# A change to a kernel

A Trainium2 kernel in Tile. Each change is traced through the code before it is run; then its result is given, and at the end why.

## The inputs

From the reference program:

~~~python
D_MODEL = 1024
BATCH = 1
SEQ = 1024
DEPTH = 1
N_META = 16
HEAD_DIM = 64
SWA_Q_HEADS = D_MODEL // (2 * HEAD_DIM)
SWA_KV_HEADS = max(SWA_Q_HEADS // 4, 1)
SWA_GROUP = SWA_Q_HEADS // SWA_KV_HEADS
FOX_HEADS = D_MODEL // (2 * HEAD_DIM)
SWA_Q_W = SWA_Q_HEADS * HEAD_DIM
SWA_KV_W = SWA_KV_HEADS * HEAD_DIM
FOX_W = FOX_HEADS * HEAD_DIM
D_MIX = SWA_Q_W + FOX_W
OFF_QA = SWA_Q_W
OFF_KA = OFF_QA + SWA_KV_W
OFF_VA = OFF_KA + SWA_KV_W
OFF_QB = OFF_VA + FOX_W
OFF_KB = OFF_QB + FOX_W
OFF_VB = OFF_KB + FOX_W
D_PROJ = OFF_VB + FOX_HEADS
WINDOW = 128
BLOCK = 128
N_BUCKETS = 32
MAX_DISTANCE = 128
D_FF = -(-8 * D_MODEL // (3 * 256)) * 256
EPS = 1e-6
NEG_INF = -1e30
kernel_name = "hymba_swa_sink_fox_t5bias_sandwich"
_drawn_inputs = setup_inputs
def setup_inputs(seed: int = 0) -> dict:
    key = jax.random.key(seed)
    ks = jax.random.split(key, 14)
    f32 = jnp.float32
    gain = lambda k: 1.0 + 0.05 * jax.random.normal(k, (DEPTH, D_MODEL), f32)
    return {
        "x": jax.random.normal(ks[0], (BATCH, SEQ, D_MODEL), f32),
        "meta_tokens": jax.random.normal(ks[1], (N_META, D_MODEL), f32),
        "rel_bias": 0.5 * jax.random.normal(ks[2], (N_BUCKETS, SWA_Q_HEADS), f32),
        "ln_pre_mix": gain(ks[3]),
        "ln_post_mix": gain(ks[4]),
        "ln_pre_ffn": gain(ks[5]),
        "ln_post_ffn": gain(ks[6]),
        "w_in": jax.random.normal(ks[7], (DEPTH, D_MODEL, D_PROJ), f32) * D_MODEL ** -0.5,
        "b_forget": jax.random.uniform(ks[8], (DEPTH, FOX_HEADS), f32, minval=1.0, maxval=5.0),
        "sinks": 0.5 * jax.random.normal(ks[9], (DEPTH, SWA_Q_HEADS), f32),
        "w_out": jax.random.normal(ks[10], (DEPTH, D_MIX, D_MODEL), f32) * D_MIX ** -0.5,
        "w_gate_up": jax.random.normal(ks[11], (DEPTH, D_MODEL, 2 * D_FF), f32) * D_MODEL ** -0.5,
        "w_down": jax.random.normal(ks[12], (DEPTH, D_FF, D_MODEL), f32) * D_FF ** -0.5,
    }
def setup_inputs(seed=0):
    import zlib
    import numpy as np
    out = dict(_drawn_inputs(seed))
    spreads = {}
    factors = {'sinks': 8.0}
    for name, (base, spread) in spreads.items():
        noise = np.random.default_rng([zlib.crc32(name.encode()), seed]).standard_normal(out[name].shape)
        drawn = base * np.exp(spread * noise) if base else spread * noise
        out[name] = __import__('jax').numpy.asarray(drawn.astype(out[name].dtype))
    for name, factor in factors.items():
        out[name] = (out[name] * factor).astype(out[name].dtype)
    return out
~~~

## The kernel

This version passes the check below. Parts that the changes do not touch are left out, as marked.

~~~python
import itertools
import math
from collections import deque
from contextlib import ExitStack
import numpy as np
import concourse.bass as bass
import concourse.tile as tile
from concourse import mybir
from concourse.masks import make_identity
from concourse._compat import with_exitstack
F32 = mybir.dt.float32
F32R = mybir.dt.float32r
# ... lines 13 to 16 left out
DRAM = bass.MemoryType.DRAM
P = 128
D = 1024
# ... lines 20 to 23 left out
NK = D // P
NT = SEQ // P
DFF = 2816
NF = DFF // P
NP = NF // 2
HALF = 512
# ... lines 30 to 83 left out
def hymba_kernel(ctx, tc, x, meta, rel_bias, g_pre_mix, g_post_mix, g_pre_ffn, g_post_ffn,
# ... lines 85 to 98 left out
    pe, act, dve, pool, sp = [Pinned(e, n) for e, n in (
        (nc.tensor, "pe"), (nc.scalar, "act"), (nc.vector, "dve"), (nc.gpsimd, "pool"), (nc.sync, "sp"))]
# ... lines 101 to 106 left out
    def split(src, hi, lo, hi_src=None):
        act.copy(hi, src if hi_src is None else hi_src)
        dve.tensor_tensor(lo, src, f(hi), op=ALU.subtract)
    def split_weights(src, hi, lo, n=1, lo_eng=None):
        m = src.shape[1] // n
        for i in range(n):
            c = slice(i * m, (i + 1) * m)
            pool.tensor_scalar(hi[:, c], src[:, c], 1.0, 1.0, op0=ALU.mult, op1=ALU.mult)
            (lo_eng or dve).tensor_tensor(lo[:, c], src[:, c], f(hi[:, c]), op=ALU.subtract)
    dram = ctx.enter_context(tc.tile_pool(name="dram", bufs=1, space=DRAM))
    cp = ctx.enter_context(tc.tile_pool(name="consts", bufs=1, side="left"))
    ws = ctx.enter_context(tc.tile_pool(name="wstage", bufs=1, side="right"))
    def raw_tile(name, shape=(P, NK, P)):
        return ws.tile(list(shape), F32, name=name, tag="raw", bufs=3)
# ... lines 121 to 128 left out
    bias_dram = dram.tile([8, P, VROW], F32, name="bias_dram")
    cum_dram = dram.tile([8, L], F32, name="cum_dram")
    mix_dram = dram.tile([D, SEQ], F32, name="mix_dram")
    h1_dram = dram.tile([SEQ, D], F32, name="h1_dram")
    act_dram = {n: [dram.tile([P, HALF], F32, name=f"act{n}_{i}") for i in range(NP)] for n in ("11", "12", "22", "1", "2", "3", "4")}
    down_dram = {n: [dram.tile([P, HALF], F32, name=f"down{n}_{i}") for i in range(NP)] for n in ("1", "2", "3", "4")}
    def rstd_of(ss, pl, name):
        v = pl.tile([P, 1], F32, name=name + "v", tag="rsv", bufs=4)
        r = pl.tile([P, 1], F32, name=name + "r", tag="rsr", bufs=4)
        pool.tensor_scalar(v, ss, 1.0 / D, EPS, op0=ALU.mult, op1=ALU.add)
# ... lines 139 to 155 left out
    def ps(tag, name, shape=(P, 512)):
        tag, n = {"S": ("X", 5), "T": ("X", 5), "O": ("O", 1), "G": ("G", 2)}[tag]
# ... lines 158 to 162 left out
    def load_in(later=False):
        c0 = w_order[len(w_ready)]
        raw = raw_tile(f"wi{c0}")
        sp.dma_start(raw, w_in[0, :, c0:c0 + P].rearrange("(k p) c -> p k c", p=P))
        if c0 == 640:
            both = ap_.tile([P, 2, NK, P], F32R, name="wva", tag="v", bufs=2)
            hi, lo = both[:, 0], both[:, 1]
# ... lines 170 to 173 left out
        if later:
            return (lambda: pool.tensor_scalar(hi, raw, 1.0, 1.0, op0=ALU.mult, op1=ALU.mult),
                    lambda eng: eng.tensor_tensor(lo, raw, f(hi), op=ALU.subtract))
# ... lines 177 to 183 left out
    def load_x(t, pl, tag, bufs=3):
# ... lines 185 to 213 left out
    for half in range(2):
        pb = ps("S", f"pgain{half}")
# ... lines 216 to 219 left out
    def split_bias():
# ... lines 221 to 224 left out
        dve.tensor_tensor(tabr[SEL_LO:], tabx[SEL_LO:], f(tabr[SEL_LO:]), op=ALU.subtract)
    def bias_vector(h, engines):
        vec = ap_.tile([P, VROW], F32, name=f"vec{h}", tag="qs", bufs=4)
        for s0, s1 in ((0, 336), (336, VL)):
            pb = ps("S", f"pb{h}{s0}")[:, :s1 - s0]
# ... lines 230 to 233 left out
    def norm_sums(t):
        n, xt = NM if t < 0 else P, xt_of[t]
        hn = ap_.tile([P, D], F32, name=f"hn{t}", tag="P", bufs=4)
# ... lines 237 to 240 left out
        pool.tensor_scalar(v[:n], ss[:n], 1.0 / D, EPS, op0=ALU.mult, op1=ALU.add)
# ... lines 242 to 260 left out
    def project(dst, w, c0, n):
        hi, lo = w
        for k in range(NK):
# ... lines 264 to 268 left out
            yield 3 * n * PE_NS
    def q_tiles(name):
        return [ap_.tile([P, SEQ], F32R, name=f"qs{name}{e}", tag="qs", bufs=4) for e in "eo"]
    def q_chunk(w, qs, c, name):
        g = ps("G", f"pq{name}{c}")
        yield from project(g, w, NM + c * 512, 512)
        cs = slice(c * 512, (c + 1) * 512)
        for e in range(2):
            h, l = slice(e * 64, e * 64 + 64), slice(64 - e * 64, 128 - e * 64)
            act.mul(qs[e][h, cs], g[h], 0.125)
            dve.scalar_tensor_tensor(qs[e][l, cs], g[h], 0.125, f(qs[e][h, cs]), op0=ALU.mult, op1=ALU.subtract)
    def v_chunk(w, vt, vm, i, name):
        c0, n = CHUNKS[i]
        g = ps("G", f"pv{name}{i}")
        yield from project(g[:, :n], w, c0, n)
        st = ap_.tile([P, 384], F32, name=f"vst{name}{i}", tag="vst", bufs=1)
        act.copy(st[:, :n], g[:, :n])
        def transposes():
            off = 0
            if i == 0:
# ... lines 289 to 291 left out
                for r in (0, 32):
                    act.copy(vm[r:r + NM, :, 0:64], src)
                    dve.tensor_tensor(vm[r:r + NM, :, 64:128], src, f(vm[0:NM, :, 0:64]), op=ALU.subtract)
# ... lines 295 to 304 left out
    def ka_chunk(w, i):
        c0, n = CHUNKS[i]
        g = ps("G", f"pka{i}")
        yield from project(g[:, :n], w, c0, n)
        for e in range(2):
# ... lines 310 to 312 left out
            if i == 0:
                m = g[h, 0:NM].unsqueeze(1).broadcast_to([64, NT, NM])
                act.copy(kda[e][h, :, 0:NM], m)
                dve.tensor_tensor(kla[e][h, :, 0:NM], m, f(kda[e][h, :, 0:NM]), op=ALU.subtract)
# ... lines 317 to 324 left out
    def run(g):
        for _ in g:
            pass
    ready_tiles = [0]
    def first_chunks():
        for i, tiles in enumerate((1, 4, 7)):
            yield tiles
            if i < 2:
                yield from v_chunk(wv, va, vma, i, "a")
            if i == 1:
                yield from q_chunk(wq, qs_of[0], 0, "a0")
            yield from ka_chunk(wk, i)
            if i == 2:
                yield from v_chunk(wv, va, vma, i, "a")
                yield from q_chunk(wq, qs_of[0], 1, "a0")
# ... lines 340 to 351 left out
    def warm_up(n):
        w = ps("S", f"warm{len(warm)}", (P, 4, P))
# ... lines 354 to 403 left out
    dve.tensor_tensor(wf[:, :, 8:16], wf_raw, f(wf[:, :, 0:8]), op=ALU.subtract)
# ... lines 405 to 407 left out
    def fill_step():
        while queue:
            label, g, held = queue[0]
            got = held.pop() if held else next(g, None)
            if got is None:
                queue.popleft()
                done.add(label)
# ... lines 415 to 433 left out
    def fill_q(c):
        if c >= 2:
            yield f"att{c - 2}"
        w = take_w(c * P)
        qs_of[c] = q_tiles(f"a{c}")
        for i in range(2):
            yield from q_chunk(w, qs_of[c], i, f"a{c}")
    def fill_gates():
        fT = ap_.tile([16, L], F32, name="fT", tag="cum", bufs=2)
        for i in range(3):
            c0, n = CHUNKS[i]
            g = ps("G", f"pf{i}")
            for k in range(NK):
                pe.matmul(g[0:16, :n], wf[:, k, :], hnh[:, k, c0:c0 + n], start=k == 0, stop=False)
                pe.matmul(g[0:16, :n], wf[:, k, :], hnl[:, k, c0:c0 + n], start=False, stop=k == NK - 1)
                yield 2 * n * PE_NS
# ... lines 450 to 452 left out
    def fill_gates2():
# ... lines 454 to 461 left out
        for r, t in ((slice(0, NM), slice(0, 1)), (slice(0, P), slice(1, 9))):
            dve.tensor_copy(z[r, t], tp[r, t, 0:8])
            dve.tensor_tensor(z[r, t], tp[r, t, 8:16], z[r, t], op=ALU.add)
        yield 9 * TR_NS
        dve.tensor_tensor(z, z, bfb.unsqueeze(1).broadcast_to([P, 9, 8]), op=ALU.add)
# ... lines 467 to 470 left out
        dve.tensor_scalar(w1, e1, 2.0, None, op0=ALU.add)
# ... lines 472 to 474 left out
        dve.tensor_scalar(a1, w2, 2.0 / 17, 2.0 / 15, op0=ALU.mult, op1=ALU.add)
        for d in (13, 11, 9, 7, 5, 3, 1):
            dve.tensor_tensor(a1, a1, w2, op=ALU.mult)
            dve.tensor_scalar(a1, a1, 2.0 / d, None, op0=ALU.add)
        dve.tensor_tensor(a1, a1, w1, op=ALU.mult)
        dve.tensor_scalar(z, z, 0.0, None, op0=ALU.max)
        dve.tensor_tensor(a1, a1, z, op=ALU.add)
        gate["a1"] = a1
    def fill_gates3():
        a1 = gate["a1"]
        spT = ap_.tile([8, L], F32, name="spT", tag="cum", bufs=2)
        for i, ts_ in enumerate(((0, 1, 2, 3), (4, 5, 6, 7), (8,))):
# ... lines 487 to 494 left out
            yield len(ts_) * TR_NS
        dve.tensor_tensor_scan(spT, spT, spT, 0.0, op0=ALU.add, op1=ALU.bypass)
# ... lines 497 to 499 left out
    def fill_v():
# ... lines 501 to 503 left out
        for i in range(3):
            yield from v_chunk(wv, vt, vm, i, "b0")
    def fill_pair(p):
        if p == 0:
            vt, vm = early_v
        else:
# ... lines 510 to 512 left out
            for i in range(3):
                yield from v_chunk(wv, vt, vm, i, f"b{p}")
                if i == 1:
                    yield f"att{p + 2}"
        wq = take_w(768 + p * P)
        qs = q_tiles(f"b{p}")
        yield from q_chunk(wq, qs, 0, f"b{p}")
# ... lines 520 to 522 left out
        yield "att1" if p == 0 else f"att{p + 3}e"
        for i in range(3):
            c0, n = CHUNKS[i]
            g = ps("G", f"pk{p}{i}")
            yield from project(g[:, :n], wk, c0, n)
            cs = slice(c0, c0 + n)
            for e in range(2):
                h, o = slice(e * 64, e * 64 + 64), slice(64 - e * 64, 128 - e * 64)
                act.copy(kd[e][h, cs], g[h, :n])
                dve.tensor_tensor(kl[e][h, cs], g[h, :n], f(kd[e][h, cs]), op=ALU.subtract)
# ... lines 533 to 535 left out
        yield from q_chunk(wq, qs, 1, f"b{p}")
        flush()
        ops_of[p] = vt, vm, qs, kd, kl
    def o_out(o, cols, half_shape, mix, mcols, e, name):
# ... lines 540 to 542 left out
        dve.tensor_tensor(mcols(mix, h), cols(o, h), tmp[h], op=ALU.add)
# ... lines 544 to 554 left out
        def __init__(self, cost, emit, after, gives=None, latency=0.0, before=None):
# ... lines 556 to 564 left out
    class Window:
# ... lines 566 to 573 left out
        def scores(self):
# ... lines 575 to 578 left out
            self.p = pt_ = ap_.tile([P, 4, BW], F32, name=f"P{c}{u}", tag="P", bufs=4)
            mx, ls, nm, es = [ap_.tile([P, 2, 2], F32, name=f"{x}{c}{u}", tag=x, bufs=4) for x in ("mx", "ls", "nm", "es")]
            nsb = nsink[:, 2 * c:2 * c + 2].unsqueeze(1).broadcast_to([P, 2, 2])
            def row(j, e):
                b = 2 * u + j
                c0, w = (0, WSLOT) if b == 0 else (WSLOT * (b - 1) + NM, BW)
                s = ps("S", f"s{c}{b}{e}")
# ... lines 586 to 588 left out
                dve.tensor_tensor_reduce(
                    out=pt_[:, 2 * j + e, BW - w:], in0=s[:, :w], in1=bt[:, e, BW:] if b == 0 else bt[:, e, 0:BW],
                    scale=1.0, scalar=NEG, op0=ALU.add, op1=ALU.max, accum_out=mx[:, j, e:e + 1])
# ... lines 592 to 597 left out
                if e == 1 and j == 1:
                    dve.tensor_tensor(es, nm, nsb, op=ALU.subtract)
                    act.activation(es, es, AF.Exp)
                    dve.tensor_tensor(ls, ls, es, op=ALU.add)
# ... lines 602 to 608 left out
        def outputs(self):
# ... lines 610 to 614 left out
            def t_meta():
# ... lines 616 to 620 left out
                dve.tensor_tensor(pm[32:32 + NM], tm, f(pm[0:NM]), op=ALU.subtract)
# ... lines 622 to 652 left out
    class Forget:
# ... lines 654 to 663 left out
        def scores(self):
# ... lines 665 to 671 left out
            def block(i):
# ... lines 673 to 686 left out
                def add_max(c0, c1, s, s0, bias):
                    dve.tensor_tensor_reduce(
                        out=st["p"][:, c0:c1], in0=s[:, c0 - s0:c1 - s0], in1=bias, scale=1.0, scalar=NEG,
                        op0=ALU.add, op1=ALU.max, accum_out=st["mx"][:, st["n"]:st["n"] + 1])
                    st["n"] += 1
                def chunk(c0, c1):
                    if c0 == 0:
                        begin()
                    s = ps("S", f"sf{name}{i}_{c0}")
# ... lines 696 to 717 left out
        def outputs(self):
# ... lines 719 to 726 left out
            def t_meta():
# ... lines 728 to 731 left out
                dve.tensor_tensor(pm[32:32 + NM, 0:256], tp[0:NM, 0:256], f(pm[0:NM, 0:256]), op=ALU.subtract)
# ... lines 733 to 797 left out
    def load_rows(w, r, pl, tag, bufs, name, eng=0):
        raw = raw_tile(f"r{name}", (P, D))
# ... lines 800 to 804 left out
    def down_parts(dst, acts, ws_, t, half):
# ... lines 806 to 808 left out
        for i, ((ah, al), (wh, wl)) in enumerate(zip(acts, ws_)):
# ... lines 810 to 812 left out
            if i % 2 and i < n - 1:
                yield
    def down(*a):
        for _ in down_parts(*a):
            pass
    def rows_to_y(name, acts, wos, tiles, first, cost):
        for t in tiles:
            for half in range(2):
# ... lines 821 to 823 left out
                if first:
                    act.copy(ys, g)
                else:
                    dve.tensor_tensor(ys, g, ys, op=ALU.add)
                yield cost
# ... lines 829 to 832 left out
        raw = raw_tile(f"r{name}", (P, D))
# ... lines 834 to 848 left out
    def load_out_3():
        w2 = load_wo(2)
        both = ap_.tile([P, 2, D], F32R, name="mab", tag="v", bufs=2)
        m2 = load_parts(mix_dram, 2, both[:, 0], both[:, 1], "ma2")
# ... lines 853 to 856 left out
        raw = raw_tile(f"mb{ch}{c}", (P, 512))
# ... lines 858 to 867 left out
    def post_norm(t):
        y = y_of[t]
        dve.scalar_tensor_tensor(y, y, r_of[t], gpost[0], op0=ALU.mult, op1=ALU.mult)
        dve.tensor_tensor(y, y, xt_of[t], op=ALU.add)
        sp.dma_start(h1_dram[t * P:(t + 1) * P, :], y)
    def early_norm(t):
        square_sum(t, "ry", junk[0])
        yield
        post_norm(t)
        yield
        square_sum(t, "rh", junk[0])
        yield
    junk = []
    def fox_and_norm(*a):
        norms = deque()
        for i, cost in enumerate(rows_to_y(*a)):
            yield cost
# ... lines 885 to 903 left out
            load_x(t, ws, "raw")
        junk.append(raw_tile("junk", (P, D)))
        return [m4, m5, m6, (mix7[0][:, 0], mix7[0][:, 1])]
    units = [Window(c, u) for c in range(4) for u in range(4)]
    for p in range(3):
        units += [Forget(p, e, j) for e in range(2) for j in range(4)]
    units += [Forget(3, e, j) for jj in (0, 2) for e in range(2) for j in (jj, jj + 1)]
    done.add("q0")
    enqueue("q1", fill_q(1))
    enqueue("gates1", fill_gates())
    enqueue("q2", fill_q(2))
    enqueue("gates2", fill_gates2())
    enqueue("v0", fill_v())
    enqueue("q3", fill_q(3))
    enqueue("gates", fill_gates3())
    for p in range(4):
        enqueue(f"p{p}", fill_pair(p))
    def begin_unit(un):
        if un.label == "p0":
            need("gates")
        need(un.label)
        un.prepare()
        return un.scores()
    pinned.add("pe")
    credit[0] = FILL_FIRST
    fill()
    play([], begin_unit(units[0]), FILL_RATE0)
    for i, un in enumerate(units):
        nxt = begin_unit(units[i + 1]) if i + 1 < len(units) else []
        if isinstance(un, Forget) and (un.p, un.e, un.j) == (2, 1, 2):
            out_a = load_out_1(0)
        if yp is None and "p3" in done:
            hn_st.close()
            wap, wa_st = open_pool("wo", "right")
            yp, y_st = open_pool("y", "right")
            y_of.extend(yp.tile([P, D], F32, name=f"y{t}") for t in range(NT))
            ma, wa = load_out_2()
            enqueue("A", rows_to_y("pya", out_a[0] + ma, out_a[1] + wa, range(NT), True, 6 * 512 * PE_NS))
            mb, wb = load_out_3()
            mc, wc = load_out_1(3)
            enqueue("B", rows_to_y("pyb", mb + mc, wb + wc, range(NT), False, 6 * 512 * PE_NS))
        play(un.outputs(), nxt, un.rate())
        if isinstance(un, Window):
            if un.u == 3:
                done.add(f"att{un.c}")
        elif un.p < 3:
            if un.j == 3:
                done.add(f"att{un.p + 4}" + ("" if un.e else "e"))
        elif (un.e, un.j) == (1, 1):
            m0 = load_out_fox()
            enqueue("C", rows_to_y("pyc", m0[2:], wos_b[2:], range(4), False, 6 * 512 * PE_NS))
            enqueue("D", fox_and_norm("pyd", m0[:2], wos_b[:2], range(4), False, 6 * 512 * PE_NS))
    need("D")
    pinned.clear()
    psA.close()
    att_st.close()
    gup, gu_st = open_pool("gu", "left")
    h2p, h2_st = open_pool("hn2", "left")
    b_op = {n: [h2p.tile([P, 4, HALF], F32R, name=f"b{n}{x}") for x in "hl"] for n in ("11", "21", "22")}
    t3l = h2p.tile([P, 4, HALF], F32R, name="bt3l")
    snp, snap_st = open_pool("snap", "left")
    bp, b_st = open_pool("bst", "left")
    gfb = bp.tile([P, D], F32, name="gfb", tag="gfb", bufs=1)
    sp.dma_start(gfb, g_pre_ffn[0].partition_broadcast(P))
    psB_st = ExitStack()
    psB = psB_st.enter_context(tc.tile_pool(name="psB", bufs=1, space=PSUM, reuse_waits="tile"))
    def half_out(t, half):
        g = psB.tile([P, 512], F32, name=f"pz{t}{half}", tag="G", bufs=6)
        yield from down_parts(g, mh, wos_b, t - 4, half)
        ys = y_of[t][:, half * 512:half * 512 + 512]
        yield lambda: dve.tensor_tensor(ys, g, ys, op=ALU.add)
    for t in range(2, NT, 2):
        pair = h2p.tile([P, 2, D], F32, name=f"xt{t}", tag="late", bufs=3)
        for i in range(2):
            xt_of[t + i] = pair[:, i]
            sp.dma_start(xt_of[t + i], x[0, (t + i) * P:(t + i + 1) * P, :])
    def second_norm(t):
        y = y_of[t]
        dve.scalar_tensor_tensor(y, y, r_of[t], gfb, op0=ALU.mult, op1=ALU.mult)
    def halves(t):
# ... lines 984 to 996 stand in the diff
        for j in range(4):
            pe.transpose(tp[:, j, :], src[:, j * P:(j + 1) * P], ident)
        cs = slice(t % 4 * P, (t % 4 + 1) * P)
        hi, lo = [x[:, :, cs] for x in b_op[n]]
# ... lines 1001 to 1007 stand in the diff
        if home == "o":
            o_n[0] += 1
            if o_n[0] % 4 == 0:
                return mix71.rearrange("p a (k c) -> p a k c", k=4)
            return opp.tile([P, 2, 4, P], F32R, name=name, tag="op", bufs=3)
        pl, tag = (gup, "gu") if home == "g" else (ws, "whl")
        return pl.tile([P, 2, 4, P], F32R, name=name, tag=tag, bufs=4)
    def load_gu(f_, x):
        raw = raw_tile(f"wg{'gu'[x]}{f_}")
        c0 = x * DFF + f_ * P
        sp.dma_start(raw, w_gate_up[0, :, c0:c0 + P].rearrange("(k p) c -> p k c", p=P))
        return raw
    a_op = {}
    def split_op(f_, n, src, eng=None):
        o = a_op[f_, n] = op_tile(f"a{n}_{f_}")
        if eng is pool:
            pool.tensor_scalar(o[:, 0], src, 1.0, 1.0, op0=ALU.mult, op1=ALU.mult)
        else:
            act.copy(o[:, 0], src)
        dve.tensor_tensor(o[:, 1], src, f(o[:, 0]), op=ALU.subtract)
    def prepare_gate(f_, eng):
        raw = load_gu(f_, 0)
        def parts():
            for n, k in (("11", 0), ("12", 4)):
                split_op(f_, n, raw[:, k:k + 4], eng)
                yield
        return parts()
    def combos(f_, homes):
        g, u = load_gu(f_, 0), load_gu(f_, 1)
        a11, a12, a21, a22 = g[:, 0:4], g[:, 4:8], u[:, 0:4], u[:, 4:8]
        c1, c2 = [homes(f"cw{f_}{i}") for i in range(2)]
        s1, s2, s3, s4 = c1[:, 0], c1[:, 1], c2[:, 0], c2[:, 1]
        blocks_of[f_] = {"11": a11, "12": a12, "22": a22, "s1": s1, "s2": s2, "s3": s3, "s4": s4}
        def first():
            pool.tensor_tensor(s1, a21, a22, op=ALU.add)
            pool.tensor_tensor(s2, s1, a11, op=ALU.subtract)
        def second():
            pool.tensor_tensor(s3, a11, a21, op=ALU.subtract)
            pool.tensor_tensor(s4, a12, s2, op=ALU.subtract)
        return first, second
    blocks_of = {}
    def cw_tile(name):
        return fp.tile([P, 2, 4, P], F32, name=name, tag="cw", bufs=2)
    def split_block(f_, n):
        split_op(f_, n, blocks_of[f_][n])
    def product(dst, f_, an, bn, fresh, last, part=None):
        (bh, bl), a = b_op[bn], a_op[f_, an]
        for k in range(4) if part is None else range(2 * part, 2 * part + 2):
            pe.matmul(dst, a[:, 0, k], bh[:, k], start=fresh and k == 0, stop=False, skip_group_check=True)
            pe.matmul(dst, a[:, 0, k], bl[:, k], start=False, stop=False, skip_group_check=True)
            pe.matmul(dst, a[:, 1, k], bh[:, k], start=False, stop=last and k == 3, skip_group_check=True)
# ... lines 1059 to 1066 stand in the diff
            for part in range(2):
                product(b, f_, an, bn, True, i == 3, part)
                if part == 0:
                    yield None
# ... lines 1071 to 1081 stand in the diff
                yield from half_out(t, half)
        for f_ in SNAP + tuple(f_ for f_ in range(N_AHEAD) if f_ not in SNAP):
            yield from first_products(f_)
    work = blocks()
    follow = []
    def unit(n=1):
        for _ in range(n):
            got = next(work, None)
            for x in follow:
                x()
            follow[:] = [got] if got else []
    def first_sum(t):
        if 2 <= t < NT:
# ... lines 1095 to 1101 stand in the diff
            square_sum(n + 1, "rh", junk[0])
        unit(2)
        second_norm(n)
        if n:
            transposes(halves(n - 1)[0], "11", n - 1)
        unit()
        if n:
            transposes(halves(n - 1)[1], "21", n - 1)
        unit()
        post_norm(n + 2)
        first_sum(n + 3)
        if gate:
            run(gate)
    third = {}
    for n in range(4, 10):
        gate = prepare_gate(preps[n], act) if n in preps else None
        if n < 7:
            square_sum(n + 1, "rh", junk[0])
        if n == 6:
            b_op["t2"], b_op["t4"] = [[wap.tile([P, 4, HALF], F32R, name=f"bt{i}{x}", tag="wo", bufs=4) for x in "hl"]
                                      for i in (2, 4)]
            t1h, t1l, t3h = [h2p.tile([P, 4, HALF], F32R, name=f"b{x}", tag="late", bufs=3) for x in ("t1h", "t1l", "t3h")]
            b_op["t1"], b_op["t3"] = (t1h, t1l), (t3h, t3l)
        if n >= 6:
            late = rows_of[n - 2]
            transposes(late["t3"], "t3", n - 2, third[n - 2])
        if n < NT:
            second_norm(n)
        if 5 <= n < 9:
            first, second, third[n - 1] = combine_rows(n - 1)
            first()
        if n == 4:
            transposes(halves(3)[0], "11", 3)
        unit()
        if n >= 6:
            transposes(late["t1"], "t1", n - 2, (lambda: post_norm(n + 2)) if n + 2 < NT else lambda: None)
        elif n == 5:
            transposes(halves(4)[1], "22", 4, lambda: post_norm(7))
        else:
            post_norm(6)
        unit()
        if n == 4:
            transposes(halves(3)[1], "21", 3)
        elif 6 <= n < 9:
            transposes(halves(n - 1)[1], "22", n - 1)
        first_sum(n + 3)
        if 5 <= n < 9:
            second()
        if n == 7:
            early = iter((raw_tile("cw00", (P, 2, 4, P)), bp.tile([P, 2, 4, P], F32, name="cw01", tag="gfb", bufs=1)))
            pending = combos(0, lambda name: next(early))
            pending[0]()
        elif n == 8:
            pending[1]()
# ... lines 1156 to 1165 stand in the diff
    for n in ("s1", "s2", "s4", "s3", "22"):
        split_block(0, n)
    b_st.close()
    y_st.close()
    fp, f_st = open_pool("ffn", "right")
    opp, op_st = open_pool("op", "left")
    s_of, p5_of = {}, {}
    def s_tile(f_, c):
        s_of[f_, c] = fp.tile([P, HALF], F32, name=f"s{f_}{c}", tag="s", bufs=6)
        return s_of[f_, c]
    def after(f_, n):
        b1, b2, b3 = [banks.get((f_, i)) for i in (1, 2, 3)]
        p1 = p1_of.get(f_)
        def read(to, b):
            if p1 is None:
                act.copy(to, b)
            else:
                dve.tensor_tensor(to, b, p1, op=ALU.add)
        if n == 1:
            act.copy(s_tile(f_, 0), b1)
        elif n == 5:
            p5_of[f_] = fp.tile([P, HALF], F32, name=f"p5_{f_}", tag="p5", bufs=2)
            read(p5_of[f_], b2)
        elif n == 6:
            read(s_tile(f_, 1), b1)
        elif n in (2, 3):
            s = s_of[f_, n - 2]
            dve.tensor_tensor(s, b3 if n == 2 else b2, s, op=ALU.add)
            act.activation(s, s, AF.Silu)
        elif n == 7:
            dve.tensor_tensor(p5_of[f_], b1, p5_of[f_], op=ALU.add)
        else:
            if p1 is not None:
                dve.tensor_tensor(p1, b1, p1, op=ALU.add)
            dve.tensor_tensor(s_of[f_, 0], b1 if p1 is None else p1, s_of[f_, 0], op=ALU.mult)
            dve.tensor_tensor(s_of[f_, 1], p5_of[f_], s_of[f_, 1], op=ALU.mult)
    recipe = {1: (1, "11", "11", True, False), 5: (2, "s1", "t1", True, False), 6: (1, "s2", "t2", False, False),
              2: (3, "12", "21", True, True), 7: (1, "s3", "t3", False, False), 3: (2, "s4", "22", False, True),
              4: (1, "22", "t4", False, True)}
    def multiply(f_, n, beside=lambda: None):
        i, an, bn, fresh, last = recipe[n]
        if n == 6 and f_ in SNAP:
            banks[f_, 1], fresh = bank(f"q4_{f_}"), True
        if (f_, i) not in banks:
            banks[f_, i] = bank(f"q{i}_{f_}", "T" if i == 2 and f_ < 2 else "G")
        product(banks[f_, i], f_, an, bn, fresh, last)
        if f_ >= N_AHEAD:
            beside()
        after(f_, n)
        if f_ < N_AHEAD:
            beside()
    def combined(name, tag, op, a, b):
        r = fp.tile([P, HALF], F32, name=name, tag=tag, bufs=2)
        pool.tensor_tensor(r, a, b, op=op)
        return r
    def store_acts(i):
        a11, a21, a12, a22 = [s_of[2 * i + j, c] for j in range(2) for c in range(2)]
        for n, x in (("11", a11), ("12", a12), ("22", a22)):
            sp.dma_start(act_dram[n][i], x)
        s1 = combined(f"s1_{i}", "S", ALU.add, a21, a22)
        sp.dma_start(act_dram["1"][i], s1)
        s2 = combined(f"s2_{i}", "S", ALU.subtract, s1, a11)
        sp.dma_start(act_dram["2"][i], s2)
        pool.tensor_tensor(a21, a11, a21, op=ALU.subtract)
        sp.dma_start(act_dram["3"][i], a21)
        s4 = combined(f"s4_{i}", "S", ALU.subtract, a12, s2)
        sp.dma_start(act_dram["4"][i], s4)
    def store_down(i):
        r = fp.tile([P, 2, 2, HALF], F32, name=f"rd{i}", tag="rd", bufs=1)
        sp.dma_start(r, w_down[0, 2 * i * P:2 * (i + 1) * P, :].rearrange("(j p) (h c) -> p j h c", p=P, h=2))
        (b11, b12), (b21, b22) = [[r[:, j, h] for h in range(2)] for j in range(2)]
        pool.tensor_tensor(b22, b22, b12, op=ALU.subtract)
        pool.tensor_tensor(b12, b12, b11, op=ALU.subtract)
        pool.tensor_tensor(b11, b22, b11, op=ALU.add)
        pool.tensor_tensor(b21, b21, b11, op=ALU.subtract)
        for n, x in (("1", b12), ("2", b11), ("3", b22), ("4", b21)):
            sp.dma_start(down_dram[n][i], x)
    def block(j, h):
        return [w_down[0, (2 * i + j) * P:(2 * i + j + 1) * P, h * HALF:(h + 1) * HALF] for i in range(NP)]
    prods = [(act_dram["11"], block(0, 0), "X", True), (act_dram["1"], down_dram["1"], "Y", True),
             (act_dram["2"], down_dram["2"], "X", False), (act_dram["4"], block(1, 1), "Y", False),
             (act_dram["3"], down_dram["3"], "X", False), (act_dram["12"], block(1, 0), "Y", True),
             (act_dram["22"], down_dram["4"], "X", False)]
    steps = [(q, i) for q in range(len(prods)) for i in range(NP)]
    n_last = len(steps) - NP
    raw_of, parts_of = {}, {}
    def load(n):
        q, i = steps[n]
        raw_of[n] = r = raw_tile(f"rab{n}", (P, 2, HALF)) if n < 3 else sp_.tile([P, 2, HALF], F32, name=f"rab{n}", tag="r", bufs=4)
        for k, src in enumerate(prods[q][:2]):
            sp.dma_start(r[:, k], src[i])
    def split_step(n):
        r = raw_of.pop(n)
        parts_of[n] = []
        for k in range(2):
            if n < n_last:
                pl, tag = (gup, "gu") if n % 4 < 2 else (ws, "whl")
                hl = pl.tile([P, 2, HALF], F32R, name=f"hl{n}{k}", tag=tag, bufs=4)
            else:
                hl = last.tile([P, 2, HALF], F32R, name=f"hl{n}{k}")
            act.copy(hl[:, 0], r[:, k])
            dve.tensor_tensor(hl[:, 1], r[:, k], f(hl[:, 0]), op=ALU.subtract)
            parts_of[n].append(hl)
    held = None
# ... lines 1270 to 1275 stand in the diff
        if f_ + 1 < NF:
            first, second = pending
            parts = [lambda n=n: split_block(f_ + 1, n) for n in names]
            if len(order) < len(names):
                s2, s3 = parts[1:3], parts[3:5]
                parts = [parts[0], lambda: [c() for c in s2], lambda: [c() for c in s3]] + parts[5:]
            s0, s1 = parts[0:2]
            parts[0] = lambda: (first(), s0())
            parts[1] = lambda: (second(), s1())
        parts = iter(parts)
        for i, n in enumerate(order):
            if n == 4 and ahead:
                held = f_
                next(parts, lambda: None)()
                continue
            if i == 0 and ahead:
                if f_ in SNAP:
                    s_of[f_, 0] = early_of[f_]
                    act.activation(early_of[f_], early_of[f_], AF.Silu)
                else:
                    after(f_, 1)
                    after(f_, 2)
            multiply(f_, n, next(parts, lambda: None))
            if i == 0 and held is not None and held != f_:
                multiply(held, 4)
                held = None
        if f_ + 2 < NF:
            pending = combos(f_ + 2, cw_tile)
        j = f_ - 1
        if j > 0 and j % 2:
            store_acts(j // 2)
            store_down(j // 2)
    store_down(NP - 1)
    store_acts(NP - 1)
    pinned.difference_update(("pe", "act", "dve", "pool"))
    op_st.close()
    snap_st.close()
    h2_st.close()
    f_st.close()
    wa_st.close()
    psB_st.close()
    psC = ctx.enter_context(tc.tile_pool(name="psC", bufs=1, space=PSUM, reuse_waits="tile"))
    rows, rows_st = open_pool("rows", "left")
    last, last_st = open_pool("last", "left")
    sp_, s_st = open_pool("stage", "right")
    y = [rows.tile([P, D], F32, name=f"ff{t}") for t in range(NT)]
    gpost2 = rows.tile([P, D], F32, name="gpost2")
    X = [psC.tile([P, HALF], F32, name=f"px{i}", tag="X0" if i < 2 else "X1", bufs=2) for i in range(2)]
    Y = [psC.tile([P, HALF], F32, name=f"py{i}", tag="Y", bufs=4) for i in range(4)]
    X += [psC.tile([P, HALF], F32, name=f"px{i}", tag="X1", bufs=2) for i in range(2, 4)]
    def products(n, tiles):
        q, i = steps[n]
        a, b = parts_of[n]
        banks, fresh = {"X": X, "Y": Y}[prods[q][2]], prods[q][3]
        for t in tiles:
            ts_ = slice(t * P, (t + 1) * P)
            for k, (ah, bh) in enumerate(((0, 0), (0, 1), (1, 0))):
                pe.matmul(banks[t], a[:, ah, ts_], b[:, bh], start=fresh and i == 0 and k == 0,
                          stop=i == NP - 1 and k == 2, skip_group_check=True)
    def half(t, h):
        return y[t][:, h * HALF:(h + 1) * HALF]
    sums, h1_of = {}, {}
    def half_sum(t, h, src):
        if t not in sums:
            sums[t] = rows.tile([P, 2], F32, name=f"sf{t}")
        junk = rows.tile([P, HALF], F32, name=f"jk{t}{h}", tag="jk", bufs=2)
        act.activation(junk, src, AF.Square, accum_out=sums[t][:, h:h + 1])
        dve.tensor_tensor(half(t, h), src, gpost2[:, h * HALF:(h + 1) * HALF], op=ALU.mult)
    def load_h1(t):
        h1_of[t] = raw_tile(f"h1{t}", (P, D))
        sp.dma_start(h1_of[t], h1_dram[t * P:(t + 1) * P, :])
    def last_norm(t):
        sa = rows.tile([P, 1], F32, name=f"sa{t}")
        dve.tensor_tensor(sa, sums[t][:, 0:1], sums[t][:, 1:2], op=ALU.add)
        r = rstd_of(sa, ws, f"rf{t}")
        for h in range(2):
            hs = slice(h * HALF, (h + 1) * HALF)
            dve.scalar_tensor_tensor(half(t, h), half(t, h), r, h1_of[t][:, hs], op0=ALU.mult, op1=ALU.add)
            sp.dma_start(out[0, t * P:(t + 1) * P, hs], half(t, h))
    def product_done(q):
        for t in range(4):
# ... lines 1357 to 1362 left out
            elif q == 3:
                dve.tensor_tensor(half(t, 1), Y[t], half(t, 1), op=ALU.add)
                half_sum(t, 1, half(t, 1))
            elif q == 4:
                dve.tensor_tensor(half(t + 4, 1), X[t], half(t + 4, 1), op=ALU.add)
                half_sum(t + 4, 1, half(t + 4, 1))
            elif q == 5:
                if t == 3:
                    load_h1(t)
                dve.tensor_tensor(half(t, 0), Y[t], half(t, 0), op=ALU.add)
# ... lines 1373 to 1376 left out
    early = n_last
    for n in range(n_last):
# ... lines 1379 to 1388 left out
        if n >= NP and n % 5 == 0 and early < len(steps):
            load(early)
            split_step(early)
            early += 1
# ... lines 1393 to 1396 left out
    while early < len(steps):
        load(early)
        split_step(early)
        early += 1
# ... lines 1401 to 1413 left out
def kernel(**inputs):
# ... lines 1415 to 1422 left out
    for i, (shape, dtype) in enumerate(_OUTS):
# ... lines 1424 to 1429 left out
~~~

## The check

Each version is built for the chip and then run in the instruction-level simulator with its race detector on. The run must end, and the outputs must be finite and agree with the reference within bounds. A version can fail by a data race, a semaphore race, a deadlock, NaN or inf, wrong values, a read of memory that it has not written, or a refusal by the build. The simulator fills memory that was never written with NaN and refuses most reads of bytes that still belong to an earlier tile. Tile gives a tile its slot at its first write; tiles of one tag take their slots in the order in which the code first writes them, while other ready work may be reordered; a deadlock over slots is found when the kernel is built.

## Change 1, to the kernel above

~~~diff
--- before.py
+++ after.py
@@ -984,13 +984,13 @@
         return y_of[t][:, 0:HALF], y_of[t][:, HALF:]
     def combine_rows(t):
         (b11, b21), (b12, b22) = halves(t - 4), halves(t)
-        t3, t1, t2, t4 = c = [bp.tile([P, HALF], F32, name=f"c{n}_{t}", tag="cb", bufs=6) for n in (3, 1, 2, 4)]
-        rows_of[t] = dict(zip(("t3", "t1", "t2", "t4"), c))
+        t3, t1 = [bp.tile([P, HALF], F32, name=f"c{n}_{t}", tag="cb", bufs=4) for n in (3, 1)]
+        rows_of[t] = {"t3": t3, "t1": t1, "t2": b11, "t4": b21}
         def first():
             pool.tensor_tensor(t3, b22, b12, op=ALU.subtract)
             pool.tensor_tensor(t1, b12, b11, op=ALU.subtract)
-        return (first, lambda: pool.tensor_tensor(t2, t3, b11, op=ALU.add),
-                lambda: dve.tensor_tensor(t4, b21, t2, op=ALU.subtract))
+        return (first, lambda: pool.tensor_tensor(b11, t3, b11, op=ALU.add),
+                lambda: dve.tensor_tensor(b21, b21, b11, op=ALU.subtract))
     rows_of = {}
     def transposes(src, n, t, between=lambda: None):
         tp = psB.tile([P, 4, P], F32, name=f"tz{n}{t}", tag="T", bufs=2)
@@ -1001,7 +1001,7 @@
         act.copy(hi, tp)
         between()
         dve.tensor_tensor(lo, tp, f(hi), op=ALU.subtract)
-    op_homes = iter("gggg" + "wwww" + "gg" + "ggwww" + "oooow" + "ggggo" + "wwwwo" + "ggggo" + ("wwwwooo" + "ggggooo") * NF)
+    op_homes = iter("gggg" + "wwww" + "gggg" + "wwwwg" + "oooog" + "wwwwo" + "ggggo" + "wwwwo" + "ggggo" + ("wwwwooo" + "ggggooo") * NF)
     o_n = [0]
     def op_tile(name):
         home = next(op_homes)
@@ -1059,8 +1059,19 @@
     def bank(name, tag="G"):
         return psB.tile([P, HALF], F32, name=name, tag=tag, bufs=6 if tag == "G" else 2)
     banks = {}
-    N_AHEAD, SNAP = 5, (3, 4)
+    N_AHEAD, SNAP = 6, (3, 4, 5)
     p1_of, early_of = {}, {}
+    snap_dram = dram.tile([P, 2, HALF], F32, name="snap_dram")
+    def keep(f_, b):
+        dve.tensor_tensor(early_of[f_], b, p1_of[f_], op=ALU.add)
+        if f_ == 5:
+            for i, x in enumerate((p1_of[f_], early_of[f_])):
+                sp.dma_start(snap_dram[:, i], x)
+    def bring_back(f_):
+        early_of[f_] = s_tile(f_, 0)
+        p1_of[f_] = fp.tile([P, HALF], F32, name=f"p1_{f_}", tag="S", bufs=2)
+        for i, x in enumerate((p1_of[f_], early_of[f_])):
+            sp.dma_start(x, snap_dram[:, i])
     def first_products(f_):
         for i, (an, bn) in ((1, ("11", "11")), (3, ("12", "21"))):
             banks[f_, i] = b = bank(f"q{i}_{f_}")
@@ -1071,11 +1082,11 @@
             if f_ not in SNAP:
                 yield lambda: None
             elif i == 1:
-                both = snp.tile([P, 2, HALF], F32, name=f"early{f_}")
+                both = (snp if f_ < 5 else bp).tile([P, 2, HALF], F32, name=f"early{f_}")
                 p1_of[f_], early_of[f_] = both[:, 0], both[:, 1]
                 yield lambda f_=f_, b=b: act.copy(p1_of[f_], b)
             else:
-                yield lambda f_=f_, b=b: dve.tensor_tensor(early_of[f_], b, p1_of[f_], op=ALU.add)
+                yield lambda f_=f_, b=b: keep(f_, b)
     def blocks():
         for t in range(4, 8):
             for half in range(2):
@@ -1095,7 +1106,7 @@
             square_sum(t, "ry", junk[0])
     pinned.update(PINB)
     first_sum(2)
-    preps = {0: 3, 1: 4, 4: 0, 5: 1, 6: 2}
+    preps = {0: 3, 1: 4, 4: 5, 5: 0, 6: 1, 7: 2}
     for n in range(4):
         gate = prepare_gate(preps[n], act) if n in preps else None
         if n:
@@ -1156,10 +1167,11 @@
         unit()
         if n >= 6:
             transposes(late["t2"], "t2", n - 2)
-        if n >= 7:
+        if n >= 6:
             unit()
-        if n >= 6:
             transposes(late["t4"], "t4", n - 2)
+        if 7 <= n < 9:
+            unit()
         if gate:
             run(gate)
     unit(20)
@@ -1270,6 +1282,8 @@
     pending = combos(1, cw_tile)
     for f_ in range(NF):
         ahead = f_ < N_AHEAD
+        if f_ == 4:
+            bring_back(5)
         order = (5, 6, 3, 7, 4) if ahead else (1, 5, 6, 2, 7, 3, 4)
         names = ("s1", "s2", "s4", "s3", "22") if f_ + 1 < N_AHEAD else ("11", "s1", "s2", "12", "s3", "s4", "22")
         parts = [lambda: [load(n) for n in range(3)]] + [lambda: None] + [lambda n=n: split_step(n) for n in range(3)]
~~~

### Trace

1. Hunks in order.
- `combine_rows`: t2 and t4 now overwrite `b11`/`b21` in `y_of[t-4]`. Tag "cb" goes from 6 bufs to 4.
- `op_homes`: new home order for tags "gu", "whl" and "op".
- `N_AHEAD, SNAP` becomes `6, (3, 4, 5)`. `snap_dram`, `keep` and `bring_back` are new. `bring_back` takes one "s" tile (bufs 6) and one "S" tile (bufs 2) of `fp`.
- `first_products`: the f_=5 pair lives in `bp`, and the lambda calls `keep`.
- `preps`: gates 5, 0, 1, 2 at n = 4, 5, 6, 7.
- The tail of loop n has other `unit()` counts.
- Main loop: `bring_back(5)` at the start of f_=4.

2. In-place t2/t4. Does anything still need the old `b11`? `first()` reads it for `t1` on pool before `b11 = t3 + b11`, a tracked write after read. The "11"/"21" transposes of rows 0..3 end at n=4 (`transposes(halves(3)[1], "21", 3)`), and the first `combine_rows` is at n=5, on row 0. `t4 = b21 - b11` reads the new `b11`, which is t2. Values hold.

3. "cb" with 4 slots: n=5 writes 2 and n=6 writes 2. n=7 needs the slots of t=4, whose t3 and t1 are transposed at n=6. At each n the t3 tile of n-1 is read by `second()` and transposed at n+1, so two generations suffice.

4. `bp` bytes per partition: cb loses 2 × 2048 = 4096, and `early5` adds 2 × 512 × 4 = 4096. The net change is zero.

5. Units. `first_products` gives 4 units per f_, so 24 for six. Loop counts: n=4: 3, n=5: 3, n=6: 4, n=7: 5, n=8: 5, n=9: 4, sum 24, if the first loop's 16 units match `half_out` (`down_parts` has lines left out, but the old numbers, 21 calls for 20 units, agree with that). f_=3 takes units 1–4, f_=4 5–8, f_=5 9–12, f_=0 13–16, f_=1 17–20, f_=2 21–24. Gate 5 is split at the end of n=4, gate 0 at n=5, gate 1 at n=6, gate 2 at n=7, each before its first unit.

6. Homes for the gates. "gu": 3.11, 3.12, 4.11, 4.12, then gate 1 at the end of n=6 (3's tiles are released by unit 4, in n=5), then gate 2 at the end of n=7 (4's are released by unit 8, in n=6). "whl": 5.11, 5.12, 0.11, 0.12, then 0.s1, s2, s4, s3 after all units; 0.22 goes to "gu". No "o" home is drawn before `opp` opens: the first 4+4+4+5 = 17 letters hold none.

7. Raw tiles at n=7: wg2, g0, u0 and cw00 are four tiles for 3 slots. Does `pending[0]()` on pool hang at cw00? It waits for wg2, which `run(gate)` reads on act and dve at the end of n=7. The work between (units, t2 and t4 transposes of row 5) needs only pool results issued earlier: t2 of row 5 came from `second()` at n=6. Pool stalls for a while, then proceeds, with no cycle. The junk tile's last use is `square_sum(7)` at n=6.

8. `keep(5)`: dve writes `early_of[5]`, then sp stores both halves to `snap_dram`, before `b_st.close()`. `bring_back` reassigns both names before f_=5 reads them. The DRAM round trip is on one Tile tile, so it is tracked. Shapes are [P, 512] on both sides.

9. "s" slots at f_=4: s2_0, s2_1, s3_1, s5_0, s4_1 are five of 6 (s3_0 and s4_0 are in `snp`). This fits.

10. "S" slots, 2 in all. `p1_of[f_] = fp.tile(..., tag="S", bufs=2)` is first written by the sp DMA at the start of f_=4. Its readers are `read` for n=5 and n=6 at f_=5, then `dve.tensor_tensor(p1, b1, p1, ...)` and the multiply after it in `after(5, 4)`. For f_=5, `ahead` is true, so n == 4 sets `held = f_` and runs the next of `parts`, without the multiply. `multiply(held, 4)` runs at f_=6 after i == 0. So `p1_5` keeps one slot from f_=4 until f_=6.

11. Who else takes "S" in that span? At the end of f_=4, j = 3, so `store_acts(1)` runs. `s1 = combined(f"s1_{i}", "S", ...)` takes the second slot. `s2 = combined(f"s2_{i}", "S", ALU.subtract, s1, a11)` reads s1 while it writes a new "S" tile. s1_1 cannot be released before this instruction, since it is an operand. The only other slot is `p1_5`. So the pool write of s2_1 must wait for `after(5, 4)` on dve at f_=6.

12. Can dve reach f_=6 with pool stopped there? At f_=5 the names for f_+1 = 6 are the seven, and `parts[0]` calls `first()`, the pool sums of `combos(6)`. These follow s2_1 on pool. `parts[1]` then runs `second()` and `split_block(6, "s1")`: `act.copy(o[:, 0], src)` reads the pool sum s1 of block 6, and `dve.tensor_tensor(o[:, 1], src, f(o[:, 0]), ...)` follows it. Both stand in code before `multiply(held, 4)`. Hence pool s2_1 → slot of p1_5 → dve at f_=6 → dve and act splits at f_=5 → pool `first()` of block 6 → behind s2_1 on pool. That is a cycle.

13. Could pool take block 6's sums ahead of s2_1? `PINB` is in a line left out, but `pinned.difference_update(("pe", "act", "dve", "pool"))` comes after this loop, which points to pool, act and dve being held in code order throughout. The Trainium skill's page "VectorE: DVE Perf Modes" does not bear on slots; the cycle needs only code order on each queue.

14. Before the change, "S" was used only by `store_acts`: s1 and s2 filled two slots, s4 took s1's after its store, and no long-lived tile stood there. `early3`/`early4` keep their p1 in `snp`. The new tile is what removes the second slot.

15. Weighing. The row sums, gate homes, unit counts and DRAM round trip hold on the printed lines. The one fault is on tag "S": three simultaneous tiles (p1_5, s1_1, s2_1) are needed against bufs=2, and p1_5's last reader lies behind work that waits on the blocked pool queue. It does not depend on timing once the engines keep code order. The forecast is a slot deadlock, found when the kernel is built.

Verdict before the run: it deadlocks (chance of passing: 6 in 100).

### Result

The version deadlocked.

~~~text
DeadlockException: Deadlock detected!
Tile rd2_8052 (needed by I-8053, InstDMACopy from kernel.py::94) is waiting for a slot of tag 'rd' of pool 'ffn' (bufs=1); all of that tag's slots are held by rd1_7779.
Tile s2_1_7771 (needed by I-7772, InstTensorTensor from kernel.py::94) is waiting for a slot of tag 'S' of pool 'ffn' (bufs=2); all of that tag's slots are held by p1_5_7665, s1_1_7768.
Tile wgu7_7889 (needed by I-7890, InstDMACopy from kernel.py::94) is waiting for a slot of tag 'raw' of pool 'wstage' (bufs=3); all of that tag's slots are held by wgg6_7759, wgg7_7887, wgu6_7761.
If the tiles on a line above must be live at the same time, raise bufs= for their tag or give some of them another tag.
  line 1439, in kernel: with tile.TileContext(nc) as tc:
~~~

## Trying a fix

Steps 10 to 12 already found this fault. The message's "S" line belongs to them: `s2_1` waits with `bufs=2` while `p1_5` and `s1_1` hold both slots. The waits for `rd2` and `wgu7` follow from the stopped pool queue. `p1_5` needs a slot outside "S"; tag "s" has exactly one spare, which costs no bytes.

~~~diff
--- before.py
+++ after.py
@@ -1070,5 +1070,5 @@
     def bring_back(f_):
         early_of[f_] = s_tile(f_, 0)
-        p1_of[f_] = fp.tile([P, HALF], F32, name=f"p1_{f_}", tag="S", bufs=2)
+        p1_of[f_] = fp.tile([P, HALF], F32, name=f"p1_{f_}", tag="s", bufs=6)
         for i, x in enumerate((p1_of[f_], early_of[f_])):
             sp.dma_start(x, snap_dram[:, i])
~~~

"S" again serves only `store_acts`. Tag "s" peaks at six in f_=4: s2_0, s2_1, s3_1, s5_0, p1_5, s4_1. The later s5_1 waits for `store_acts(1)`, whose pool work and stores need nothing from f_=5, so no cycle forms. At f_=6 the count stays at five. The pool's size is unchanged. The risk is a second fault, in the homes or left-out lines, that the deadlock hid; the recounted homes hold. Chance of passing: 84 in 100.

The patched version passed the check.

The run confirms that the build completes and the check passes with `p1_5` under "s"; the patched version was not run on a chip. The patch cures the fault and keeps every part of the change. It gives up the spare "s" slot, so `s5_1` must wait for one that `store_acts(1)` frees. The slot need not lie outside "S", as the try put it: `bufs=3` on "S", or a tag of its own, would also serve, if pool ffn has 2048 bytes per partition left, which the printed lines do not show.

## Why change 1 failed

The deciding rule, which comes from the message and the stated slot rules, is that a tile waits until a slot of its tag is released. A release that itself depends on the waiting work, through data, a slot or a queue held in code order, never comes unless another slot of the tag is released first. Before the change, "S" served only `store_acts`, whose third tile takes the slot of the first after that one's last read and its store, so two slots sufficed.

On a chip. The build stops while the instructions are being ordered, so no program exists and nothing reaches a chip.

The trace in hindsight. Steps 10 to 12 decided it, and they hold. Step 13 rested on `PINB`, whose definition is left out, and inferred code order from `pinned.difference_update`; the deadlock fits that inference. Step 5 leaned on `down_parts`, partly left out. The patched version keeps the row sums, gate homes, `cb` count, raw-tile order and DRAM round trip, so its pass closes those doubts in the check. Step 9's five of six "s" slots left room for the one tile that the repair adds.

To carry over. When a long-lived tile is put under an existing tag, count that tag's live tiles up to the new tile's last reader, deferred steps such as `held` included, and check whether that reader lies behind the engine that would wait for the slot.
